# A change to a kernel

A Trainium2 kernel in raw Bass for eight cores. Each change is traced through the code before it is run; then its result is given, and at the end why.

## The inputs

From the reference program:

~~~python
D_MODEL = 1024
BATCH = 8
SEQ = 2048
DEPTH = 2
DEC_BATCH = 128
DEC_SEQ = 8
PAST_LEN = 16384
PAGE_SIZE = 128
LRU_WIDTH = 3 * D_MODEL // 2
LRU_BLOCKS = 8
LRU_BLOCK = LRU_WIDTH // LRU_BLOCKS
LRU_CONV = 4
LRU_C = 8.0
GLA_HEADS = 4
GLA_DK = D_MODEL // (2 * GLA_HEADS)
GLA_DV = D_MODEL // GLA_HEADS
GLA_RANK = 16
GLA_TAU = 16.0
GLA_CHUNK = 64
D_FF = ((8 * D_MODEL // 3 + 127) // 128) * 128
FFN_CONV = 3
NORM_EPS = 1e-6
IN_SIZES = (LRU_WIDTH, LRU_WIDTH, GLA_HEADS * GLA_DK, GLA_HEADS * GLA_DK, GLA_HEADS * GLA_DV,
            GLA_HEADS * GLA_DV, GLA_RANK, D_MODEL, D_MODEL)
N_IN = sum(IN_SIZES)
kernel_name = "hybrid_rglru_gla_convffn_adaln_step"
def setup_inputs(seed: int = 0) -> dict:
    key = jax.random.key(seed)
    ks = iter(jax.random.split(key, 40))
    f32 = jnp.float32
    def nrm(shape, scale=1.0):
        return jax.random.normal(next(ks), shape, f32) * scale
    D = D_MODEL
    a0 = jax.random.uniform(next(ks), (DEPTH, LRU_WIDTH), f32, 0.9, 0.999)
    s = a0 ** (1.0 / LRU_C)
    lam = jnp.log(s) - jnp.log1p(-s)
    return {
        'x_prompt': nrm((BATCH, SEQ, D)),
        'x_sample': nrm((DEC_BATCH, DEC_SEQ, D)),
        'c_prompt': nrm((BATCH, D)),
        'c_sample': nrm((DEC_BATCH, D)),
        'state_lru_h': nrm((DEPTH, DEC_BATCH, LRU_WIDTH)),
        'state_lru_conv': nrm((DEPTH, DEC_BATCH, LRU_CONV - 1, LRU_WIDTH)),
        'state_gla': nrm((DEPTH, DEC_BATCH, GLA_HEADS, GLA_DK, GLA_DV)),
        'state_ffn_conv': nrm((DEPTH, DEC_BATCH, FFN_CONV - 1, D_FF)),
        'ada_w': nrm((DEPTH, D, 6 * D), 0.3 * D ** -0.5),
        'ada_b': nrm((DEPTH, 6 * D), 0.01),
        'norm_mix_g': 1.0 + nrm((DEPTH, D), 0.02),
        'norm_ffn_g': 1.0 + nrm((DEPTH, D), 0.02),
        'w_in': nrm((DEPTH, D, N_IN), D ** -0.5),
        'lru_conv_w': nrm((DEPTH, LRU_CONV, LRU_WIDTH), LRU_CONV ** -0.5),
        'lru_conv_b': nrm((DEPTH, LRU_WIDTH), 0.01),
        'lru_wa': nrm((DEPTH, LRU_BLOCKS, LRU_BLOCK, LRU_BLOCK), LRU_BLOCK ** -0.5),
        'lru_ba': nrm((DEPTH, LRU_WIDTH), 0.01),
        'lru_wx': nrm((DEPTH, LRU_BLOCKS, LRU_BLOCK, LRU_BLOCK), LRU_BLOCK ** -0.5),
        'lru_bx': nrm((DEPTH, LRU_WIDTH), 0.01),
        'lru_lambda': lam,
        'gla_w_lr': nrm((DEPTH, GLA_RANK, GLA_HEADS * GLA_DK), GLA_RANK ** -0.5),
        'gla_b_lr': nrm((DEPTH, GLA_HEADS * GLA_DK), 0.01),
        'gla_norm_g': 1.0 + nrm((DEPTH, GLA_DV), 0.02),
        'w_branch_a': nrm((DEPTH, LRU_WIDTH, D), LRU_WIDTH ** -0.5),
        'w_branch_b': nrm((DEPTH, GLA_HEADS * GLA_DV, D), (GLA_HEADS * GLA_DV) ** -0.5),
        'w_out': nrm((DEPTH, D, D), D ** -0.5),
        'ffn_w_up': nrm((DEPTH, D, 2 * D_FF), D ** -0.5),
        'ffn_conv_w': nrm((DEPTH, FFN_CONV, D_FF), FFN_CONV ** -0.5),
        'ffn_conv_b': nrm((DEPTH, D_FF), 0.01),
        'ffn_w_down': nrm((DEPTH, D_FF, D), D_FF ** -0.5),
        'final_norm_g': 1.0 + nrm((D,), 0.02),
    }
~~~

## The kernel

This version passes the check below. Parts that the changes do not touch are left out, as marked.

~~~python
import numpy as np
from contextlib import ExitStack
import concourse.bass as bass
import concourse.mybir as mybir
from concourse.bass_utils import run_bass_kernel_spmd
F32 = mybir.dt.float32
BF16 = mybir.dt.bfloat16
AF = mybir.ActivationFunctionType
ALU = mybir.AluOpType
MUL, ADD = ALU.mult, ALU.add
NCORES = 8
D = 1024
# ... lines 13 to 18 left out
V_ADAB, V_GMIX, V_GFFN, V_LCW, V_LCB, V_LBA, V_LBX, V_LLAM, V_BLR, V_FCW, V_FCB, V_GFIN, NV = \
    0, 48, 56, 64, 112, 124, 136, 148, 160, 164, 230, 252, 260
GROUPS = [(0, 6, False), (6, 6, False), (12, 4, True)]
NG = len(GROUPS)
NMAX = 768
# ... lines 24 to 27 left out
GN = [768, 768, 640]
# ... lines 29 to 47 left out
    def up(self, *key):
        assert key not in self.now, key
        self.n += self.step
        self.now[key] = self.n
        return self.sem, self.step
    def mark(self, *key):
        self.now[key] = self.n
    def at(self, *key):
        if self.book.final:
            return self.sem, self.known[key]
        return self.sem, self.step
class Ring:
    def __init__(self, tiles):
        self.tiles, self.i, self.free, self.place, self.was = tiles, 0, [None] * len(tiles), {}, {}
    def give(self, key, sig, *done):
        self.give_at(self.i % len(self.tiles), key, sig, *done)
        self.i += 1
    def give_at(self, i, key, sig, *done):
# ... lines 66 to 68 left out
        self.free[i] = (sig, done)
# ... lines 70 to 74 left out
class Banks:
    RANGES = {"X": (0, 1, 2), "L": (3, 4), "G": (5, 6, 7), "H": (3, 5, 6, 7), "all": range(8), "out": range(6), "dn": range(4)}
    def __init__(self, tiles):
        self.tiles, self.free, self.place, self.i = tiles, [None] * len(tiles), {}, {}
    def take(self, name, key, sig, *done):
# ... lines 80 to 82 left out
        return self.take_bank(nums[i % len(nums)], key, sig, *done)
    def take_bank(self, i, key, sig, *done):
        was, self.free[i] = self.free[i], (sig, done)
# ... lines 86 to 106 left out
def program(book):
# ... lines 108 to 112 left out
    dx = [din("x%d" % g, (128, 8, GN[g])) for g in range(NG)]
    dcT = din("cT", (128, 8, 17))
    dvec = din("vec", (2, 128, NV))
# ... lines 116 to 140 left out
    with ExitStack() as ctx:
        def sb(name, shape, dt=F32):
            return ctx.enter_context(nc.sbuf_tensor(name, list(shape), dt))
        def sig(name, step=1):
            return Sig(book, ctx, nc, name, step)
        xTf = sb("xT", (128, 8 * NMAX))
        xT = xTf[:, :].rearrange("p (k n) -> p k n", n=NMAX)
# ... lines 148 to 155 left out
        actT = [U[:, 0:22 * n].rearrange("p (c n) -> p c n", n=n) for n in GN]
        smpT = U[:, 17920:17920 + 1536].bitcast(F32)
        slab_t = [sb("slab%d" % i, (128, 4096), BF16)[:, :] for i in range(5)]
        GF = sb("GF", (128, 16 * WMAX), BF16)
        gf_t = [GF[:, i * 2 * WMAX:(i + 1) * 2 * WMAX].bitcast(F32) for i in range(8)]
        xb_t = [sb("xb%d" % i, (128, WMAX), BF16)[:, :] for i in range(6)]
        kes_t = [sb("kes%d" % i, (128, 512), BF16)[:, :] for i in range(2)]
        atm_t = [sb("atm%d" % i, (128, 512), BF16)[:, :] for i in range(2)]
        ONB = sb("ONB", (128, 3 * 1024), BF16)
        on_t = [ONB[:, i * 1024:(i + 1) * 1024] for i in range(3)]
        QD = [[R2[:, h * n:(h + 1) * n] for h in range(4)] for n in GN]
        KD = [[R2[:, (4 + h) * n:(5 + h) * n] for h in range(4)] for n in GN]
        og1_t, modg_t = GF[:, 0:4096], GF[:, 4096:6144]
        scg_t = [R2[:, i * 2048:(i + 1) * 2048] for i in range(3)]
        l_t = [xTf[:, i * WMAX:(i + 1) * WMAX] for i in range(16)] + \
              [R2[:, 6144 + i * 2 * WMAX:6144 + (i + 1) * 2 * WMAX].bitcast(F32) for i in range(8)]
        kee = sb("kee", (128, 512), BF16)
        km_t = [sb("km%d" % i, (128, 512), BF16)[:, :] for i in range(2)]
        s0f_t = [GF[:, i * 1024:(i + 1) * 1024].bitcast(F32).rearrange("p (s v) -> p s v", v=256) for i in range(4)]
        qdm_t = [GF[:, 4096 + i * 512:4608 + i * 512].rearrange("p (s t) -> p s t", t=32) for i in range(2)]
        os_t = [GF[:, 5120 + i * 512:5632 + i * 512].bitcast(F32) for i in range(2)] + \
               [U[:, 19456 + i * 512:19968 + i * 512].bitcast(F32) for i in range(2)]
        s0b_t = [R2[:, 5120 + i * 512:5120 + (i + 1) * 512].rearrange("p (s v) -> p s v", v=256) for i in range(2)] + \
                [U[:, 20992:21504].rearrange("p (s v) -> p s v", v=256)]
        vec = [sb("vecs%d" % l, (128, NV)) for l in range(2)]
        gn = [sb("gns%d" % l, (128, 256)) for l in range(2)]
        der = [sb("der%d" % l, (128, 52)) for l in range(2)]
        cT = gf_t[1][:, 0:136].rearrange("p (k s) -> p k s", s=17)
        scT = sb("scT", (128, 8, 17), BF16)
        modT = [sb("modT%d" % l, (128, 48, 17)) for l in range(2)]
        A1 = [sb("A1_%d" % l, (128, 8, 17)) for l in range(2)]
        A2 = [sb("A2_%d" % l, (128, 8, 17)) for l in range(2)]
        S32 = [sb("S32_%d" % l, (128, 4, 256)) for l in range(2)]
        Sbf = [sb("Sbf%d" % l, (128, 4, 256), BF16) for l in range(2)]
        HS = [sb("HS%d" % l, (128, 12)) for l in range(2)]
        HH = [[sb("HH%d_%d" % (l, i), (128, 8, 3), BF16) for i in range(2)] for l in range(2)]
        LHo = sb("LHo", (128, 12, 3))
        FHo = sb("FHo", (128, 22, 2))
        identf = gf_t[0][:, 0:128]
        identb = sb("identb", (128, 128), BF16)
        onesb = sb("onesb", (128, 128), BF16)
        maskP = sb("maskP", (128, 128))
        maskS = sb("maskS", (128, 128))
        M16 = sb("M16", (128, 16))
        M4 = sb("M4", (128, 4))
        Rp = sb("Rp", (128, WMAX))
        lrT = sb("lrT", (16, NMAX), BF16)
        wlri = [sb("wlri%d" % l, (128, 8, 16), BF16) for l in range(2)]
        wlr = sb("wlr", (16, 512), BF16)
        lhs_t = smpT[:, 0:192].rearrange("p (c s) -> p c s", s=16)
        lcs_t = smpT[:, 192:768].rearrange("p (c s j) -> p c s j", s=16, j=3)
        ONF = ONB[:, :].bitcast(F32)
        fcs_t = ONF[:, 0:704].rearrange("p (c s j) -> p c s j", s=16, j=2)
        fco_t = ONF[:, 704:1408].rearrange("p (c s j) -> p c s j", s=16, j=2)
        Dt = sb("Dt", (128, 4, 6))
        Ds = sb("Ds", (128, 4, 16))
        hz = sb("hz", (128, 16))
        ssq = sb("ssq", (128, 24))
        junk = sb("junk", (128, 256), BF16)
        warm = sb("warm", (128, 64))
        epsc = sb("epsc", (128, 1))
        banks = Banks([ctx.enter_context(nc.psum_tensor("ps%d" % i, [128, 512], F32))[:, :] for i in range(8)])
# ... lines 218 to 223 stand in the diff
        out_lc, out_fc, out_S, out_p = sig("out_lc", 16), sig("out_fc", 16), sig("out_S", 16), sig("out_p", 16)
        landed = [sig("landed%d" % i, 16) for i in range(5)]
        landed_og, landed_mod = sig("landed_og", 16), sig("landed_mod", 16)
        landed_mg = [sig("landed_mg%d" % i, 16) for i in range(3)]
        s0_in = [sig("s0_in%d" % i, 16) for i in range(4)]
        s0_out = [sig("s0_out%d" % i, 16) for i in range(4)]
        set_act, set_dve = sig("set_act"), sig("set_dve")
        mod_pe, mod_dve = sig("mod_pe"), sig("mod_dve")
        nrm_pe, nrm_act, nrm_dve, halo = sig("nrm_pe"), sig("nrm_act"), sig("nrm_dve"), sig("halo")
        gla_pe, gla_act, gla_dve, gla_pool = sig("gla_pe"), sig("gla_act"), sig("gla_dve"), sig("gla_pool")
        lru_pe, lru_act, lru_dve, lru_pool = sig("lru_pe"), sig("lru_act"), sig("lru_dve"), sig("lru_pool")
        mrg_pe, mrg_act, mrg_dve = sig("mrg_pe"), sig("mrg_act"), sig("mrg_dve")
        prj_pe, prj_dve = sig("prj_pe"), sig("prj_dve")
        ffn_pe, ffn_act, ffn_dve = sig("ffn_pe"), sig("ffn_act"), sig("ffn_dve")
        def smp(g):
            return GROUPS[g][2]
        def ntile(g):
            return GROUPS[g][1] + (1 if smp(g) else 0)
        def unit(u):
            return u // 2, u % 2
        TA = [{2: [0], 3: [1], 4: [2], 5: [3], 6: [4], 7: [5]}] * 2 + [{2: [0], 3: [1], 4: [2], 5: [3]}]
        TN = [{4: [0], 5: [1], 6: [2], 7: [3], 8: [4, 5]}] * 2 + [{4: [0], 5: [1], 6: [2], 7: [3], 8: [4]}]
        GATES = [{6: [0], 7: [1]}] * 2 + [{8: [0, 1]}]
        SH = {3: [0], 4: [1], 5: [2], 6: [3]}
        def og_items(g, u):
            if smp(g):
                return [(4 * (u - 2) + cc, b) for cc in range(4) for b in range(2)] if u in (2, 3) else []
            return [(4 * (u % 2) + cc, u // 2 - 1) for cc in range(4)] if 1 < u < 6 else []
        def mods_br(l, g, u):
            if g or u > 5:
                return []
            places = ["", "g", "gDDBB", "g", "gCCEE", "g"]
            h = (8, 10)[l] + sum(len(s) for s in places[:u])
            return [(h + i, x) for i, x in enumerate(places[u])]
        def tiles_at(g, u):
            return TA[g].get(u, [])
        def next_tile(g, u):
            return TA[g].get(u + 1, [])
        def merge_order():
            return [(0, 0), (1, 0), (0, 1), (1, 1)] + [(m, b) for m in range(2, 8) for b in range(2)]
        def heads_s(g, u):
            return SH.get(u, []) if smp(g) else []
        def up_items():
            first = [(f, b) for b in range(2) for f in range(4)]
            return first + [(f, b) for f in range(4, 22) for b in range(2)]
        def dn_order():
            return [(mo, b) for mo in range(5) for b in range(2)] + [(mo, b) for b in range(2) for mo in range(5, 8)]
        def next_norm(l, g):
            return (1, g, 0) if l == 0 else (1, g, 2)
        slabs = Ring([(slab_t[i], landed[i]) for i in range(5)])
        scgs = Ring([(scg_t[i], landed_mg[i]) for i in range(3)])
        modgs = Ring([(modg_t, landed_mod)])
        mod_at = {}
        gfs = Ring(gf_t)
        xbs = Ring(xb_t)
        kess, atms, ons, kms, qdms = Ring(kes_t), Ring(atm_t), Ring(on_t), Ring(km_t), Ring(qdm_t)
        s0fs = Ring([(s0f_t[i], s0_in[i], s0_out[i]) for i in range(4)])
        s0bs = Ring(s0b_t)
        Ts, Ms, Is, Gs, XCs = Ring(l_t[0:4]), Ring(l_t[4:8]), Ring(l_t[8:12]), Ring(l_t[12:16] + l_t[22:23]), Ring(l_t[16:22])
        xps = Ring([l_t[23][:, 0:192], l_t[23][:, 192:384]])
        def place_norm(l, g, which, order=None, blocks=range(2)):
# ... lines 285 to 398 left out
            for j in range(12):
                for (lm, h) in mods_at("ffn", l, g, j, 12):
                    scgs.give(("mod", lm, h), mod_pe, lm, h)
                    mod_at[(lm, h)] = (scgs, ("mod", lm, h), 0)
            if l == 0:
                place_norm(1, g, 0, dn_order())
            else:
                if g + 1 < NG:
                    place_norm(0, g + 1, 0)
                place_norm(1, g, 2, dn_order())
        for g in range(NG):
            for l in range(2):
                place(l, g)
        def proj(e, out, wv, col0, src, c0, w, kc=8):
            for k in range(kc):
                mm = e.matmul(out[:, :w], lhsT=wv[:, k, col0:col0 + 128], rhs=src[:, k, c0:c0 + w], start=k == 0, stop=k == kc - 1)
            return mm
        def slab(name, l, g):
            if name == "og1" and not smp(g):
                return og1_t, landed_og.at(l, g)
            t, land = slabs.of(name, l, g)
            return t, land.at(name, l, g)
        def pool_setup(e):
            e.memset(identf, 1.0).then_inc(*konst.up("i0"))
            e.wait_ge(*konst.at("i0"))
            e.affine_select(out=identf, in_=identf, pattern=[[1, 128]], compare_op=ALU.is_equal,
                            fill=0.0, base=0, channel_multiplier=-1).then_inc(*konst.up("i1"))
            e.memset(onesb[:], 1.0).then_inc(*konst.up("ones"))
            e.memset(maskP[:], 1.0).then_inc(*konst.up("p0"))
            e.memset(maskS[:], 1.0).then_inc(*konst.up("s0"))
            e.memset(M16[:], 1.0).then_inc(*konst.up("m0"))
            e.memset(Rp[:], 1.0).then_inc(*konst.up("rp0"))
            e.memset(epsc[:], EPS).then_inc(*konst.up("eps"))
            e.wait_ge(*konst.at("eps"))
            e.tensor_copy(out=identb[:], in_=identf).then_inc(*konst.up("ib"))
            e.affine_select(out=maskP[:], in_=maskP[:], pattern=[[1, 128]], compare_op=ALU.is_ge,
                            fill=0.0, base=0, channel_multiplier=-1).then_inc(*konst.up("p1"))
            mS3 = v3(maskS[:], 8)
            e.affine_select(out=mS3, in_=mS3, pattern=[[-8, 16], [0, 8]], compare_op=ALU.is_ge,
                            fill=0.0, base=0, channel_multiplier=1).then_inc(*konst.up("s1"))
            e.affine_select(out=M16[:], in_=M16[:], pattern=[[-8, 16]], compare_op=ALU.is_ge,
                            fill=0.0, base=0, channel_multiplier=1).then_inc(*konst.up("m1"))
            e.memset(v3(Rp[:], 128)[:, :, 0:1], 0.0).then_inc(*konst.up("rp1"))
            e.wait_ge(*konst.at("m1"))
            e.affine_select(out=mS3, in_=mS3, pattern=[[8, 16], [0, 8]], compare_op=ALU.is_ge,
                            fill=0.0, base=7, channel_multiplier=-1).then_inc(*konst.up("s2"))
            e.affine_select(out=M16[:], in_=M16[:], pattern=[[8, 16]], compare_op=ALU.is_ge,
                            fill=0.0, base=7, channel_multiplier=-1).then_inc(*konst.up("m2"))
            e.wait_ge(*konst.at("m2"))
            e.tensor_tensor(out=M4[:], in0=M16[:, 0:4], in1=M16[:, 4:8], op=ADD).then_inc(*konst.up("q1"))
            e.wait_ge(*konst.at("q1"))
            e.tensor_tensor(out=M4[:], in0=M4[:], in1=M16[:, 8:12], op=ADD).then_inc(*konst.up("q2"))
            e.wait_ge(*konst.at("q2"))
            e.tensor_tensor(out=M4[:], in0=M4[:], in1=M16[:, 12:16], op=ADD).then_inc(*konst.up("q3"))
            e.affine_select(out=mS3, in_=mS3, pattern=[[8, 16], [1, 8]], compare_op=ALU.is_ge,
                            fill=0.0, base=0, channel_multiplier=-1).then_inc(*konst.up("s3"))
            for l in range(2):
                e.memset(S32[l][:], 0.0).then_inc(*konst.up("S", l))
                e.memset(Sbf[l][:], 0.0).then_inc(*konst.up("Sb", l))
                e.memset(HS[l][:], 0.0).then_inc(*konst.up("HS", l))
                for i in range(2):
                    e.memset(HH[l][i][:], 0.0).then_inc(*konst.up("HH", l, i))
# ... lines 461 to 483 stand in the diff
                e.tensor_scalar(out=der[l][:, 12:24], in0=der[l][:, 0:12], scalar1=-8.0, scalar2=None, op0=MUL).then_inc(*set_dve.up("m8", l))
                e.tensor_scalar(out=der[l][:, 24:28], in0=vec[l][:, V_BLR:V_BLR + 4], scalar1=-1.0, scalar2=None, op0=MUL)
                e.tensor_scalar(out=der[l][:, 28:40], in0=vec[l][:, V_LBA:V_LBA + 12], scalar1=0.5, scalar2=None, op0=MUL)
                e.tensor_scalar(out=der[l][:, 40:52], in0=vec[l][:, V_LBX:V_LBX + 12], scalar1=0.5, scalar2=None, op0=MUL)
                e.wait_ge(*set_dve.at("m8", l))
                e.tensor_scalar(out=der[l][:, 0:12], in0=der[l][:, 0:12], scalar1=-4.0, scalar2=None, op0=MUL).then_inc(*set_dve.up("der", l))
        def pool_slab(e, name, l, g, src, n):
            t, land = slabs.of(name, l, g)
            wait_if(e, slabs.before(name, l, g))
            e.dma_start(out=t[:, 0:n], in_=src).then_inc(*land.up(name, l, g))
        def pool_mod_first(e):
            for h in (4, 5, 6, 7, 0, 1, 2, 3):
                pool_mod(e, 0, h)
        def pool_mod(e, l, h):
            ring, key, half = mod_at[(l, h)]
            t, land = ring.of(*key)
            if half == 0:
                wait_if(e, ring.before(*key))
            e.dma_start(out=t[:, 2048 * half:2048 * half + 2048], in_=dada[l, h]).then_inc(*land.up("mod", l, h))
        def pe_mod(e, l, h, name="all"):
            pe_mods(e, l, [h], name)
        def pe_mods(e, l, hs, name):
            if hs[0] == 4 and l == 0:
                e.wait_ge(*set_act.at("sc"))
            ps, was = banks.take(name, ("mods", l, hs[0]), mod_dve, l, hs[-1])
            wait_if(e, was)
            for i, h in enumerate(hs):
                ring, key, half = mod_at[(l, h)]
                t, land = ring.of(*key)
                e.wait_ge(*land.at("mod", l, key[2] if ring is not slabs else key[2] + 1))
                wv = slab_k(t[:, 2048 * half:2048 * half + 2048], 8, 256)
                pv = ps[:, 34 * i:34 * i + 34].rearrange("p (m s) -> p m s", s=17)
                mod_in[(l, h)] = pv, hs[-1]
                for mi in range(2):
                    for k in range(8):
                        mm = e.matmul(pv[:, mi, :], lhsT=wv[:, k, mi * 128:(mi + 1) * 128], rhs=scT[:, k, :], start=k == 0, stop=k == 7)
                mm.then_inc(*mod_pe.up(l, h))
        mod_in = {}
        def dve_mod(e, l, h):
            pv, last = mod_in[(l, h)]
            e.wait_ge(*mod_pe.at(l, last))
            e.tensor_tensor(out=modT[l][:, 2 * h:2 * h + 2, :], in0=pv, in1=bc3(vec[l][:, V_ADAB + 2 * h:V_ADAB + 2 * h + 2], 17),
                            op=ADD).then_inc(*mod_dve.up(l, h, "whole"))
            if 8 <= h < 12:
                e.wait_ge(*mod_dve.at(l, h, "whole"))
                e.tensor_scalar(out=modT[l][:, 2 * h:2 * h + 2, :], in0=modT[l][:, 2 * h:2 * h + 2, :], scalar1=0.5, scalar2=None,
                                op0=MUL).then_inc(*mod_dve.up(l, h))
            else:
                mod_dve.mark(l, h)
            if h in (7, 19):
                i = 0 if h == 7 else 1
                At, sc_off, gcol = ((A1[l], 8, V_GMIX), (A2[l], 32, V_GFFN))[i]
                e.wait_ge(*mod_dve.at(l, h))
                e.tensor_scalar(out=At[:], in0=modT[l][:, sc_off:sc_off + 8, :], scalar1=1.0, scalar2=None, op0=ADD).then_inc(*mod_dve.up(l, "one", i))
                e.wait_ge(*mod_dve.at(l, "one", i))
                e.tensor_tensor(out=At[:], in0=At[:], in1=bc3(vec[l][:, gcol:gcol + 8], 17), op=MUL).then_inc(*mod_dve.up(l, "fin", i))
        def sp_x(e, g):
            for k in range(8):
                if k == 0:
# ... lines 543 to 555 stand in the diff
                e.wait_ge(*prj_dve.at(0, g, "dn", mo, b))
                e.dma_start(out=xsc[g][:, mo, c0:c0 + w], in_=xT[:, mo, c0:c0 + w]).then_inc(*st_x.up(g, mo, b))
        def sp_reload_x(e, l, g):
            e.wait_ge(*lru_dve.at(l, g, "yA", 7, 2))
            if l == 1:
                e.wait_ge(*st_x.at(g, 7, 1))
            for k in range(8):
                e.wait_ge(*mrg_dve.at(l, g, "add", max(k - 1, 0), 1))
                e.dma_start(out=xT[:, k, 0:GN[g]], in_=(dx if l == 0 else xsc)[g][:, k, :]).then_inc(*re_x[k].up(l, g))
        def sp_store_y(e, g):
            for b in range(2):
                c0, w = BLOCKS[g][b][0:2]
                for k in range(8):
                    e.wait_ge(*nrm_dve.at(1, g, 2, "y", b, k))
                    e.dma_start(out=oy[g][:, k, c0:c0 + w], in_=xT[:, k, c0:c0 + w]).then_inc(*st_y.up(g, b, k))
        def x_of(l, which, g):
            return x2T if (l, which) == (0, 0) and g > 0 else xT
        def x_ready(l, g, which, k, b):
# ... lines 574 to 580 stand in the diff
            if k == 0:
                done = (nrm_dve, l, g, 2, "y", b, 7) if which == 2 else (nrm_dve, l, g, which, "free", b)
                ss, was = banks.take_bank(bank, ("ss", l, g, which, b), *done)
                wait_if(e, was)
            ss = banks.of("ss", l, g, which, b)
            e.wait_ge(*nrm_act.at(l, g, which, "sq", b, k))
            e.matmul(ss[:, :w], lhsT=onesb[:], rhs=xbs.of("sq", l, g, which, b, k)[:, :w], start=k == 0, stop=k == 7).then_inc(*nrm_pe.up(l, g, which, b, k))
        def act_sq(e, l, g, which, b, k):
            c0, w = BLOCKS[g][b][0:2]
            wait_if(e, xbs.before("sq", l, g, which, b, k))
            e.wait_ge(*x_ready(l, g, which, k, b))
            e.activation(out=xbs.of("sq", l, g, which, b, k)[:, :w], in_=x_of(l, which, g)[:, k, c0:c0 + w],
                         func=AF.Square).then_inc(*nrm_act.up(l, g, which, "sq", b, k))
        def act_rs(e, l, g, which, b):
            w = BLOCKS[g][b][1]
            ss = banks.of("ss", l, g, which, b)
            e.wait_ge(*nrm_pe.at(l, g, which, b, 7))
            e.activation(out=ss[:, :w], in_=ss[:, :w], func=AF.Ln, scale=1.0 / D, bias=epsc[:, 0:1]).then_inc(*nrm_act.up(l, g, which, "ln", b))
            e.wait_ge(*nrm_act.at(l, g, which, "ln", b))
            e.activation(out=ss[:, :w], in_=ss[:, :w], func=AF.Exp, scale=-0.5).then_inc(*nrm_act.up(l, g, which, "rs", b))
        def dve_t(e, l, g, which, b, k):
            At = (A1, A2)[which][l]
            c0, w, pw, sw = BLOCKS[g][b]
            rs = banks.of("ss", l, g, which, b)
            if k == 0:
                if g == 0:
                    e.wait_ge(*mod_dve.at(l, "fin", which))
                e.wait_ge(*nrm_act.at(l, g, which, "rs", b))
            wait_if(e, gfs.before("t", l, g, which, b, k))
            t = e.scalar_tensor_tensor(out=gfs.of("t", l, g, which, b, k)[:, :pw], in0=x_of(l, which, g)[:, k, c0:c0 + pw], scalar=At[:, k, 0:1],
                                       in1=rs[:, :pw], op0=MUL, op1=MUL)
            t.then_inc(*nrm_dve.up(l, g, which, "t", b, k))
            if k == 7:
                if not sw:
                    nrm_dve.mark(l, g, which, "free", b)
                    return
                for k2 in range(8):
                    tmp = gfs.of("ts", l, g, which, k2)
                    t3 = v3(tmp[:, :sw], 8)
                    wait_if(e, gfs.before("ts", l, g, which, k2))
                    op = e.tensor_tensor(out=tmp[:, :sw], in0=x_of(l, which, g)[:, k2, c0 + pw:c0 + w], in1=rs[:, pw:w], op=MUL)
                    op.then_inc(*nrm_dve.up(l, g, which, "ts", k2))
                    if k2 == 7:
                        nrm_dve.mark(l, g, which, "free", b)
                    e.wait_ge(*nrm_dve.at(l, g, which, "ts", k2))
                    e.tensor_tensor(out=t3, in0=t3, in1=bc3(At[:, k2, 1:17], 8), op=MUL).then_inc(*nrm_dve.up(l, g, which, "ta", k2))
                    e.wait_ge(*nrm_dve.at(l, g, which, "ta", k2))
                    e.tensor_tensor(out=v3(hT[:, k2, 3 + c0 + pw:3 + c0 + w], 8), in0=t3, in1=bc3(modT[l][:, 24 * which + k2, 1:17], 8),
                                    op=ADD).then_inc(*nrm_dve.up(l, g, which, "hs", k2))
        def act_h(e, l, g, which, b, k):
            c0, w, pw, sw = BLOCKS[g][b]
            pl, pg, pw_ = (l, g, 0) if which == 1 else (0, g, 1) if l == 1 else (1, g - 1, 1)
            if (b, k) == (1, 0) and 0 <= pg < NG - 1:
                e.wait_ge(*halo.at(pl, pg, pw_, "out"))
            e.wait_ge(*nrm_dve.at(l, g, which, "t", b, k))
            if (l, g, which) == (0, 0, 0):
                e.wait_ge(*mod_dve.at(0, k // 2))
            e.activation(out=hT[:, k, 3 + c0:3 + c0 + pw], in_=gfs.of("t", l, g, which, b, k)[:, :pw], func=AF.Identity,
                         bias=modT[l][:, 24 * which + k, 0:1]).then_inc(*nrm_act.up(l, g, which, "h", b, k))
        def h_ready(e, l, g, which, b):
            e.wait_ge(*nrm_act.at(l, g, which, "h", b, 7))
            if BLOCKS[g][b][3]:
# ... lines 643 to 645 left out
        def dve_y(e, g, b, k):
# ... lines 647 to 650 left out
            xs = xT[:, k, c0:c0 + w]
            e.scalar_tensor_tensor(out=xs, in0=xs, scalar=vec[1][:, V_GFIN + k:V_GFIN + k + 1], in1=rs[:, :w],
                                   op0=MUL, op1=MUL).then_inc(*nrm_dve.up(1, g, 2, "y", b, k))
        def pool_halo(e, l, g, which, *old_done):
# ... lines 655 to 659 left out
            else:
                e.wait_ge(*konst.at("HH", l, which))
# ... lines 662 to 708 left out
        def act_lg(e, l, g, b, h):
# ... lines 710 to 713 left out
            e.activation(out=e1[:, :w], in_=banks.of("lg", l, g, b, h)[:, :w], func=AF.Exp, scale=-1.0, bias=der[l][:, 24 + h:25 + h]).then_inc(*gla_act.up(l, g, "e1", b, h))
# ... lines 715 to 794 left out
        def act_og(e, l, g, items):
            for (c, b) in items:
                c0, w = BLOCKS[g][b][0:2]
                e.wait_ge(*gla_pe.at(l, g, "og", c, b))
                e.activation(out=yBT[g][:, c, c0:c0 + w], in_=banks.of("og", l, g, c, b)[:, :w],
                             func=AF.Silu).then_inc(*gla_act.up(l, g, "og", c, b))
# ... lines 801 to 823 left out
            e.tensor_tensor(out=v3(atms.of(l, g, t)[:, :], 128), in0=v3(banks.of("at", l, g, t), 128), in1=bcm(m[:], 4),
                            op=MUL).then_inc(*gla_dve.up(l, g, "atm", t))
# ... lines 826 to 902 left out
                e.scalar_tensor_tensor(out=on[:, h * 256:(h + 1) * 256], in0=O, scalar=ssq[:, po + 8 + h:po + 9 + h], in1=gn[l][:], op0=MUL, op1=MUL).then_inc(*gla_dve.up(l, g, "on", t, h))
# ... lines 904 to 1049 left out
        def dve_conv(e, l, g, u, chunks=range(3)):
            g3, b = unit(u)
            c0, w, pw, sw = BLOCKS[g][b]
            cw = vec[l][:, V_LCW:V_LCW + 48]
            for ci in chunks:
# ... lines 1055 to 1061 left out
                e.tensor_scalar(out=xc[:, :w], in0=ps[:, 3:3 + w], scalar1=cw[:, 36 + c:37 + c], scalar2=vec[l][:, V_LCB + c:V_LCB + c + 1],
# ... lines 1063 to 1095 left out
        def act_tanh(e, l, g, u):
            g3, b = unit(u)
            w = BLOCKS[g][b][1]
            dr = der[l]
# ... lines 1100 to 1106 left out
        def act_exps(e, l, g, u, after=None):
            g3, b = unit(u)
            w = BLOCKS[g][b][1]
            dr = der[l]
# ... lines 1111 to 1385 left out
        def pe_G(e, l, g, m, name="all"):
# ... lines 1387 to 1407 left out
        def pe_merge(e, l, g):
# ... lines 1409 to 1412 left out
            for (m, b) in merge_order():
# ... lines 1414 to 1417 left out
                PA, was = banks.take("all", ("A", l, g, m, b), mrg_dve, l, g, "A", m, b)
# ... lines 1419 to 1425 left out
                PB, was = banks.take("all", ("B", l, g, m, b), mrg_dve, l, g, "B", m, b)
# ... lines 1427 to 1466 left out
        def dve_resid(e, l, g, name, mo, b, gate_off):
# ... lines 1468 to 1472 left out
            xs = xT[:, mo, c0:c0 + pw]
            op = e.scalar_tensor_tensor(out=xs, in0=ps[:, :pw], scalar=modT[l][:, gate_off + mo, 0:1], in1=xs, op0=MUL, op1=ADD)
            if sw:
                tmp = kes_t[mo % 2][:, 0:2 * sw].bitcast(F32)
                xs = xT[:, mo, c0 + pw:c0 + w]
# ... lines 1478 to 1549 left out
        def pe_up(e, l, g):
            for i, (f, b) in enumerate(up_items()):
# ... lines 1552 to 1558 left out
                UG, was = banks.take("all", ("ug", l, g, f, b), ffn_dve, l, g, "taps", f, b)
                wait_if(e, was)
                proj(e, UG, tiled_view(t, 0, ci, 8), 0, hT, c0 + 1, w + 2).then_inc(*ffn_pe.up(l, g, "ug", f, b))
                UV, was = banks.take("all", ("uv", l, g, f, b), ffn_dve, l, g, "act", f, b)
# ... lines 1563 to 1567 left out
        def act_up(e, l, g):
            items = up_items()
            for i in range(len(items) + 1):
                if i < len(items):
# ... lines 1572 to 1577 left out
                    e.activation(out=cv[:, :w], in_=ps[:, 2:2 + w], func=AF.Identity, scale=vec[l][:, V_FCW + 44 + f:V_FCW + 45 + f],
                                 bias=vec[l][:, V_FCB + f:V_FCB + f + 1]).then_inc(*ffn_act.up(l, g, "tap", f, b))
# ... lines 1580 to 1588 left out
                if i > 0:
# ... lines 1590 to 1593 left out
                    e.activation(out=cv[:, :w], in_=cv[:, :w], func=AF.Silu).then_inc(*ffn_act.up(l, g, "silu", f, b))
        def dve_up(e, l, g):
            items = up_items()
            cw = vec[l][:, V_FCW:V_FCW + 66]
# ... lines 1598 to 1674 left out
                for b in range(2):
                    act_sq(e, *nn, b, mo)
                if ahead and mo < 4:
                    for i in range(4):
                        act_h(e, 0, g + 1, 0, mo // 2, 4 * (mo % 2) + i)
            for mo in range(5, 8):
                act_sq(e, *nn, 0, mo)
            act_sq(e, *nn, 1, 5)
            act_rs(e, *nn, 0)
            if l == 0:
                for k in range(4):
                    act_h(e, *nn, 0, k)
            act_sq(e, *nn, 1, 6)
            if l == 0:
                for k in range(4, 8):
                    act_h(e, *nn, 0, k)
            act_sq(e, *nn, 1, 7)
        def dve_dn(e, l, g):
            ahead = l == 1 and g + 1 < NG
            for mo in range(5):
                for b in range(2):
                    dve_resid(e, l, g, "dn", mo, b, 40)
                if ahead and mo < 4:
                    for i in range(4):
                        dve_t(e, 0, g + 1, 0, mo // 2, 4 * (mo % 2) + i)
                if mo < 3:
                    for (lm, h) in mods_at("ffn", l, g, 9 + mo, 12):
                        dve_mod(e, lm, h)
            for mo in range(5, 8):
                dve_resid(e, l, g, "dn", mo, 0, 40)
            dve_resid(e, l, g, "dn", 5, 1, 40)
            for i in range(2):
                for k in range(4):
                    if l == 0:
                        dve_t(e, 1, g, 0, 0, 4 * i + k)
                    else:
                        dve_y(e, g, 0, 4 * i + k)
                dve_resid(e, l, g, "dn", 6 + i, 1, 40)
        def sp_ffn_in(e, l, g):
            if smp(g):
                e.wait_ge(*gla_pe.at(l, g, "yt", ntile(g) - 1))
                e.dma_start(out=ONF[:, 0:704], in_=dfc[l].rearrange("p c s j -> p (c s j)")).then_inc(*in_fc.up(l))
        def sp_ffn_out(e, l, g):
            if smp(g):
                e.wait_ge(*ffn_act.at(l, g, "fc", 21))
                e.dma_start(out=ofcs[l], in_=fco_t).then_inc(*out_fc.up(l))
                e.wait_ge(*ffn_dve.at(l, g, "taps", 21, 1))
                e.dma_start(out=ofcp[l], in_=FHo[:]).then_inc(*out_p.up("fc", l))
        def run_pe(e):
            e.wait_ge(*konst.at("all"))
            for h in (4, 5, 6, 7):
                pe_mod(e, 0, h)
            for k in range(8):
                pe_ss(e, 0, 0, 0, 0, k, 4)
            for h in (0, 1, 2, 3):
                pe_mod(e, 0, h)
            for g in range(NG):
                for l in range(2):
                    pe_branches(e, l, g)
                    pe_merge(e, l, g)
                    pe_out(e, l, g)
                    pe_up(e, l, g)
# ... lines 1737 to 1748 stand in the diff
                    act_merge(e, l, g)
                    act_out(e, l, g)
                    act_up(e, l, g)
# ... lines 1752 to 1764 stand in the diff
                    dve_merge(e, l, g)
                    dve_out(e, l, g)
                    dve_up(e, l, g)
                    dve_dn(e, l, g)
            for k in range(8):
                dve_y(e, NG - 1, 1, k)
        def pool_rs(e, g):
            if smp(g):
                e.wait_ge(*gla_dve.at(1, g - 1, "cum", 1, 3))
                e.memset(Rp[:, 256:384], 1.0).then_inc(*halo.up("R1"))
                e.wait_ge(*halo.at("R1"))
                e.memset(v3(Rp[:, 256:384], 8)[:, :, 0:1], 0.0).then_inc(*halo.up("Rs"))
        def pool_wlr(e, l, g):
            if (l, g) != (0, 0):
                pl, pg = (0, g) if l == 1 else (1, g - 1)
                e.wait_ge(*gla_pe.at(pl, pg, "lg", 1, 3))
            e.dma_start(out=wlr[:], in_=dwlr[l]).then_inc(*in_wlr.up(l, g))
        def run_pool(e):
            pool_setup(e)
            pool_mod_first(e)
            for l in range(2):
                e.dma_start(out=wlri[l][:], in_=dwlri[l].rearrange("p (k n) -> p k n", n=16)).then_inc(*in_lri.up(l))
            pool_wlr(e, 0, 0)
            pool_halo(e, 0, 0, 0)
            for name, src, n in (("xl0", dwxl[0, 0], 3968), ("q", dwqv[0, 0], 4096), ("k", dwqv[0, 1], 4096),
                                 ("gl0", dwgl[0, 0], 3968), ("v0", dwqv[0, 2], 4096)):
                pool_slab(e, name, 0, 0, src, n)
            pool_halo_keep(e, 0, 0, 0)
            for g in range(NG):
                for l in range(2):
                    pool_branches(e, l, g)
                    pool_merge(e, l, g)
                    if (l, g) != (1, NG - 1):
                        pool_wlr(e, *((1, g) if l == 0 else (0, g + 1)))
                    if l == 1 and g + 1 < NG:
# ... lines 1800 to 1805 stand in the diff
            for g in range(NG):
                for l in range(2):
                    if smp(g):
                        if l == 1:
                            e.wait_ge(*out_lc.at("c", 0))
                        else:
                            e.wait_ge(*prj_pe.at(1, g - 1, "out", 7, 1))
                        e.dma_start(out=smpT[:, 0:192], in_=dlh[l].rearrange("p c s -> p (c s)")).then_inc(*in_lc.up("lh", l))
                        e.dma_start(out=smpT[:, 192:768], in_=dlc[l].rearrange("p c s j -> p (c s j)")).then_inc(*in_lc.up("lc", l))
                        sp_sample(e, l, g)
                    sp_reload_x(e, l, g)
                    sp_branches_out(e, l, g)
                    sp_ffn_in(e, l, g)
                    if l == 1 and g + 1 < NG:
                        sp_x(e, g + 1)
                    sp_ffn_out(e, l, g)
                    if l == 0:
                        sp_store_x(e, g)
                sp_store_y(e, g)
            e.wait_ge(*st_y.at(NG - 1, 1, 7))
            for q in range(4, 8):
                for l in range(2):
                    e.wait_ge(*s0fs.of(l, 3, q)[2].at(l, 3, q))
            e.wait_ge(*out_lc.at("c", 1))
            e.wait_ge(*out_fc.at(1))
            e.wait_ge(*out_S.at(1, 3))
            e.wait_ge(*out_p.at("fc", 1))
        block = ctx.enter_context(nc.Block())
        @block.tensor
        def _(e):
            run_pe(e)
        @block.scalar
        def _(e):
            run_act(e)
        @block.vector
        def _(e):
            run_dve(e)
        @block.gpsimd
        def _(e):
            run_pool(e)
        @block.sync
        def _(e):
            run_sp(e)
    return nc
def build_nc():
    book = Book()
    program(book)
    book.final = True
    return program(book)
_CACHE = {}
def _fm(a, nchunks):
    a = np.asarray(a)
    lead = a.shape[:-1]
    a = a.reshape(lead + (nchunks, 128))
    nd = a.ndim
    perm = (nd - 1, nd - 2) + tuple(range(nd - 2))
    return np.ascontiguousarray(a.transpose(perm))
def kernel(x_prompt, x_sample, c_prompt, c_sample, state_lru_h, state_lru_conv, state_gla, state_ffn_conv,
           ada_w, ada_b, norm_mix_g, norm_ffn_g, w_in, lru_conv_w, lru_conv_b, lru_wa, lru_ba, lru_wx, lru_bx,
           lru_lambda, gla_w_lr, gla_b_lr, gla_norm_g, w_branch_a, w_branch_b, w_out, ffn_w_up, ffn_conv_w,
           ffn_conv_b, ffn_w_down, final_norm_g):
    f32 = np.float32
# ... lines 1868 to 1870 left out
    vec = np.zeros((2, 128, NV), f32)
    for l in range(2):
        vec[l, :, V_ADAB:V_ADAB + 48] = np.asarray(ada_b[l], f32).reshape(48, 128).T
        vec[l, :, V_GMIX:V_GMIX + 8] = np.asarray(norm_mix_g[l], f32).reshape(8, 128).T
        vec[l, :, V_GFFN:V_GFFN + 8] = np.asarray(norm_ffn_g[l], f32).reshape(8, 128).T
        vec[l, :, V_LCW:V_LCW + 48] = np.asarray(lru_conv_w[l], f32).reshape(4, 12, 128).transpose(2, 0, 1).reshape(128, 48)
        vec[l, :, V_LCB:V_LCB + 12] = np.asarray(lru_conv_b[l], f32).reshape(12, 128).T
        vec[l, :, V_LBA:V_LBA + 12] = np.asarray(lru_ba[l], f32).reshape(12, 128).T
        vec[l, :, V_LBX:V_LBX + 12] = np.asarray(lru_bx[l], f32).reshape(12, 128).T
        vec[l, :, V_LLAM:V_LLAM + 12] = np.asarray(lru_lambda[l], f32).reshape(12, 128).T
        vec[l, :, V_BLR:V_BLR + 4] = np.asarray(gla_b_lr[l], f32).reshape(4, 128).T
        vec[l, :, V_FCW:V_FCW + 66] = np.asarray(ffn_conv_w[l], f32).reshape(3, 22, 128).transpose(2, 0, 1).reshape(128, 66)
        vec[l, :, V_FCB:V_FCB + 22] = np.asarray(ffn_conv_b[l], f32).reshape(22, 128).T
        vec[l, :, V_GFIN:V_GFIN + 8] = np.asarray(final_norm_g, f32).reshape(8, 128).T
# ... lines 1885 to 1910 left out
    up = retile(ffn_w_up).reshape(2, 22, 2, 128, 1024).transpose(0, 1, 3, 2, 4)
# ... lines 1912 to 1914 left out
    shared = {
        "vec": vec, "gn": gnb,
# ... lines 1917 to 1930 left out
    for c in range(NCORES):
# ... lines 1932 to 1941 left out
        m["cT"] = _fm(call, 8)
# ... lines 1943 to 1977 left out
~~~

## The check

Each version is built for the chip and then run in the instruction-level simulator with its race detector on. The run must end, and the outputs must be finite and agree with the reference within bounds. A version can fail by a data race, a semaphore race, a deadlock, NaN or inf, wrong values, a read of memory that it has not written, or a refusal by the build. The simulator fills memory that was never written with NaN and refuses most reads of bytes that still belong to an earlier tile. The race detector takes semaphore waits and drains, with what follows from them, as order. Queue order serves between TensorE's matmuls and transposes, except in the row-tile case below; on another engine it does not order a compute instruction's write after an earlier compute instruction's read, whatever the distance. It also counts as data races, when nothing orders them, two engines on one PSUM bank and 32-partition quadrant, reads included; two matmuls from different row tiles of one tiling mode into one bank and quadrant; and two Pool instructions in which different Q7 cores both read or both write the same 16 partitions, the cores being counted from each operand's start partition. A wait on an engine's compute instruction covers its earlier compute instructions. Most reads of SBUF or PSUM bytes last written under another tensor's name are refused, padding included.

## Change 1, to the kernel above

~~~diff
--- before.py
+++ after.py
@@ -218,6 +218,7 @@
         konst = sig("konst")
         in_vec, in_c, in_lri, in_wlr = sig("in_vec", 16), sig("in_c", 16), sig("in_lri", 16), sig("in_wlr", 16)
         in_x = [sig("in_x%d" % k, 16) for k in range(8)]
+        in_xb = [sig("in_xb%d" % k, 16) for k in range(8)]
         re_x = [sig("re_x%d" % k, 16) for k in range(8)]
         st_x, st_y = sig("st_x", 16), sig("st_y", 16)
         in_lc, in_fc = sig("in_lc", 16), sig("in_fc", 16)
@@ -461,23 +462,22 @@
             e.wait_ge(*konst.at("HH", 1, 1))
             e.memset(warm[:], 0.0).then_inc(*konst.up("all"))
         def sp_setup(e):
-            e.dma_start(out=cT, in_=dcT).then_inc(*in_c.up("c"))
             for l in range(2):
-                e.dma_start(out=vec[l][:], in_=dvec[l]).then_inc(*in_vec.up("vec", l))
+                if l == 1:
+                    e.dma_start(out=vec[l][:], in_=dvec[l]).then_inc(*in_vec.up("vec", l))
                 e.dma_start(out=gn[l][:], in_=dgn[l]).then_inc(*in_vec.up("gn", l))
+        def act_c(e):
+            e.wait_ge(*konst.at("all"))
+            e.wait_ge(*in_c.at("vec"))
+            e.activation(out=scT[:], in_=cT, func=AF.Silu).then_inc(*set_act.up("sc"))
         def act_setup(e):
-            e.wait_ge(*konst.at("all"))
-            e.wait_ge(*in_c.at("c"))
-            e.activation(out=scT[:], in_=cT, func=AF.Silu).then_inc(*set_act.up("sc"))
             e.wait_ge(*in_vec.at("gn", 1))
             for l in range(2):
                 e.activation(out=der[l][:, 0:12], in_=vec[l][:, V_LLAM:V_LLAM + 12], func=AF.Exp, scale=-1.0).then_inc(*set_act.up("exp", l))
             for l in range(2):
                 e.wait_ge(*set_act.at("exp", l))
                 e.activation(out=der[l][:, 0:12], in_=der[l][:, 0:12], func=AF.Ln, bias=1.0).then_inc(*set_act.up("ln", l))
-            e.wait_ge(*set_dve.at("der", 1))
         def dve_setup(e):
-            e.wait_ge(*konst.at("all"))
             e.wait_ge(*in_vec.at("gn", 1))
             for l in range(2):
                 e.wait_ge(*set_act.at("ln", l))
@@ -543,13 +543,16 @@
                     e.wait_ge(*prj_pe.at(1, g - 1, "out", 7, 1))
                 e.dma_start(out=x2T[:, k, 0:GN[g]], in_=dx[g][:, k, :]).then_inc(*in_x[k].up(g, 0))
                 in_x[k].mark(g, 1)
+        def sp_c(e):
+            e.dma_start(out=cT, in_=dcT).then_inc(*in_c.up("c"))
+            e.dma_start(out=vec[0][:], in_=dvec[0]).then_inc(*in_c.up("vec"))
         def sp_x_first(e, b):
             c0, w = BLOCKS[0][b][0:2]
             if b == 1:
                 t, land = slabs.of("mod", 0, 2)
                 e.wait_ge(*land.at("mod", 0, 3))
             for k in range(8):
-                e.dma_start(out=xT[:, k, c0:c0 + w], in_=dx[0][:, k, c0:c0 + w]).then_inc(*in_x[k].up(0, b))
+                e.dma_start(out=xT[:, k, c0:c0 + w], in_=dx[0][:, k, c0:c0 + w]).then_inc(*(in_xb if b else in_x)[k].up(0, b))
         def sp_store_x(e, g):
             for (mo, b) in dn_order():
                 c0, w = BLOCKS[g][b][0:2]
@@ -574,7 +577,7 @@
             if which == 1:
                 return prj_dve.at(l, g, "out", k, b)
             if which == 0 and l == 0:
-                return in_x[k].at(g, b)
+                return (in_xb if (g, b) == (0, 1) else in_x)[k].at(g, b)
             return prj_dve.at(0 if which == 0 else 1, g, "dn", k, b)
         def pe_ss(e, l, g, which, b, k, bank):
             w = BLOCKS[g][b][1]
@@ -1737,12 +1740,14 @@
                     pe_dn(e, l, g)
             pe_ss(e, 1, NG - 1, 2, 1, 7, 4)
         def run_act(e):
-            act_setup(e)
+            act_c(e)
             for k in range(8):
                 act_sq(e, 0, 0, 0, 0, k)
             act_rs(e, 0, 0, 0, 0)
+            act_setup(e)
             for k in range(8):
                 act_h(e, 0, 0, 0, 0, k)
+            e.wait_ge(*set_dve.at("der", 1))
             for g in range(NG):
                 for l in range(2):
                     act_branches(e, l, g)
@@ -1752,13 +1757,15 @@
                     act_dn(e, l, g)
             act_rs(e, 1, NG - 1, 2, 1)
         def run_dve(e):
-            dve_setup(e)
+            e.wait_ge(*konst.at("all"))
+            e.wait_ge(*in_c.at("vec"))
             for h in (4, 5, 6, 7):
                 dve_mod(e, 0, h)
             for k in range(8):
                 dve_t(e, 0, 0, 0, 0, k)
             for h in (0, 1, 2, 3):
                 dve_mod(e, 0, h)
+            dve_setup(e)
             for g in range(NG):
                 for l in range(2):
                     dve_branches(e, l, g)
@@ -1800,6 +1807,7 @@
                         pool_rs(e, g + 1)
                     pool_ffn(e, l, g)
         def run_sp(e):
+            sp_c(e)
             sp_x_first(e, 0)
             sp_setup(e)
             sp_x_first(e, 1)
~~~

### Trace

1. The hunks, in order.
- Hunk 1 adds eight semaphores `in_xb[k]`, step 16.
- Hunk 2: `sp_setup` loses the `cT` and `vec[0]` loads, keeping `gn[0]`, `vec[1]`, `gn[1]` on `in_vec`. New `act_c` holds the Silu into `scT`, waiting on `in_c.at("vec")`. `act_setup` loses that part and its final wait on `set_dve` "der". `dve_setup` loses the `konst` wait.
- Hunk 3: new `sp_c` loads `cT` and `vec[0]`, both on `in_c`; `sp_x_first(e, 1)` increments `in_xb`.
- Hunk 4: `x_ready` returns `in_xb[k].at(0, 1)` for group 0, block 1.
- Hunk 5: `run_act` order becomes `act_c`, eight `act_sq`, `act_rs`, `act_setup`, eight `act_h`, wait on "der".
- Hunk 6: `run_dve` opens with waits on `konst` "all" and `in_c` "vec"; `dve_setup` moves behind the second `dve_mod` loop.
- Hunk 7: `run_sp` calls `sp_c` first.

2. `in_c`. `up("c")` gives 16, `up("vec")` gives 32. Can a wait be met by a mixture of the two DMAs? The Trainium skill, "DMA: Bandwidth & Descriptors", warns that with two DMAs in flight on one semaphore an intermediate count says nothing about which landed. The old wait `in_c.at("c")` is removed. Both new waits are `in_c.at("vec")` = 32, the full total, met only when both have landed. No other printed use of `in_c` exists.

3. `in_vec`. Counts: `gn[0]` 16, `vec[1]` 32, `gn[1]` 48. Both waits are `in_vec.at("gn", 1)` = 48, again the total. The key ("vec", 0) is gone; no printed line asks for it.

4. `in_x` and `in_xb`. Now `in_x[k]`: (0,0)=16; `sp_x` gives (1,0)=(1,1)=32 and (2,0)=(2,1)=48. `in_xb[k]`: (0,1)=16 only. Is the wait at 16 ordered before the increment to 32? `sp_x(e, 1)` is issued after `sp_reload_x(e, 1, 0)`, which waits on `lru_dve.at(1, 0, "yA", 7, 2)`, far downstream of ACT's first `act_sq`. The removed key (0,1) of `in_x` is read in print only by `x_ready`, which is redirected. Semaphore count: the printed list gives about 67, plus 8 makes 75, against the 256 on the core, of which some are reserved.

5. Readers of `vec[0]`, now signalled by `in_c`. DVE: `dve_mod(e, 0, 4)` reads `vec[0][:, V_ADAB + 8:V_ADAB + 10]`; `e.wait_ge(*in_c.at("vec"))` heads `run_dve`. ACT: `act_setup` reads `vec[0][:, V_LLAM:...]` after `act_c`'s wait at 32. Readers of `vec[1]` and `gn`: ACT waits 48 in `act_setup`; DVE waits 48 in `dve_setup`, before `dve_branches`. The early DVE calls are all layer 0 and touch neither. Every read has its landing wait.

6. `cT` is `gf_t[1][:, 0:136]`, and its load now starts first, with no wait. Does Pool touch those bytes? `pool_setup` writes `identf = gf_t[0][:, 0:128]`, a different slice of `GF`. Who overwrites `gf_t[1]`? `dve_t` writes a `gfs` slot after waiting `mod_dve.at(0, "fin", 0)`; `dve_mod` waits `mod_pe`, and `pe_mods` has `e.wait_ge(*set_act.at("sc"))` for h=4, so the Silu read of `cT` is complete. `identf`'s last read is covered by `konst` "all", which DVE still waits on. `act_c` keeps that wait too, covering `epsc` for `act_rs`.

7. Deadlock. ACT: `act_c`, `act_sq` ×8 (need `in_x[k]` 16), `act_rs` needs `nrm_pe` k=7, which PE issues after `pe_mod` 4..7. Those need `set_act` "sc" and landed slabs; DVE's first waits are only `konst` and `in_c`. `dve_t` needs `nrm_act` "rs". `act_setup` needs only SP's loads and itself. `act_h` k needs "t" k and `mod_dve.at(0, k // 2)`. DVE runs eight `dve_t`, then `dve_mod` 0..3; the eight "t" tiles against the eight `gf_t` slots and that DVE order are unchanged, and `place_norm` is left out. `dve_setup` needs `set_act` "ln", issued before `act_h`. ACT's wait on "der" comes after `act_h` 7, and `dve_setup` depends on nothing ACT does later. No cycle forms.

8. `set_act` counts: sc=1, exp 2 and 3, ln 4 and 5, one engine, same order. `set_dve`: m8(0)=1, der(0)=2, m8(1)=3, der(1)=4.

9. `der`. ACT: Exp writes `der[l][:, 0:12]`, waits "exp", Ln in place. DVE waits "ln", writes 12:24 from 0:12, writes 24:52, waits "m8", rewrites 0:12. ACT readers (`act_lg` with `der[l][:, 24 + h:25 + h]`, `act_tanh`, `act_exps`) come after `e.wait_ge(*set_dve.at("der", 1))` = 4, which covers the earlier unsignalled DVE writes. `act_h` between them reads `gfs` and `modT`, not `der`. Could DVE read `der` right after `dve_setup` with no wait? Before, `dve_mod` and `dve_t` self-waits stood in between. No printed DVE line reads `der` outside setup; `dve_branches` is left out.

10. Waits lost to the first ACT instructions. Before, `act_sq` (0,0,0,0,k) ran after `in_vec` 64 and "der". It reads `xT` under `x_ready` and writes an `xbs` slot under `xbs.before`; neither now depends on those waits. `act_rs` reads PSUM bank 4 after `nrm_pe`. Can DVE be on bank 4 at that time? `pe_ss` uses `take_bank(4, ...)` with `wait_if(e, was)`, and later takers wait on `nrm_dve` "free". The first mods take banks by the unchanged PE sequence. `act_setup` now overlaps `dve_t`, touching only `vec` and `der` in SBUF, which `dve_t` does not write.

11. DVE's read of `xT` in `dve_t` block 0 follows "rs", which follows all eight `act_sq` through `nrm_pe` k=7, hence the landing of every k. For block 1 the same chain runs through `in_xb[k]` = 16, one DMA per semaphore. `sp_x_first(e, 1)` keeps its wait on the mod slab. Table switches on ACT (Silu, Square, Ln, Exp) are placed by the compiler, as the Trainium skill, "ScalarE: Activation LUTs", states.

12. No memory is added, no operand changes shape or engine, and no arithmetic changes. No fault was found in the printed lines. The riskiest new access is DVE's read of `vec[0]` in `dve_mod(e, 0, 4)` without the old `in_vec` wait, closed by `e.wait_ge(*in_c.at("vec"))` at the total 32; next is ACT's read of `der`, closed by the moved wait on "der". The version should pass; the remaining risk is a race on `der` in the omitted DVE lines.

Verdict before the run: it passes the check (chance of passing: 87 in 100).

### Result

The version passed the check. It also gave the right result on a Trainium2 chip.

## Why change 1 passed

A near version failed with a semaphore race:

~~~text
SemaphoreRace: SP (I-39580) increments semaphore 105:in_x0 from 16 to 32 and is not ordered after Activation (I-21624)'s wait for it >= 16, which can be met by SP (I-39568) (incremented it to 16) and also by this update: on hardware the wait may pass after either.
~~~

From that version to this one:

~~~diff
--- before.py
+++ after.py
@@ -219,4 +219,5 @@
         in_vec, in_c, in_lri, in_wlr = sig("in_vec", 16), sig("in_c", 16), sig("in_lri", 16), sig("in_wlr", 16)
         in_x = [sig("in_x%d" % k, 16) for k in range(8)]
+        in_xb = [sig("in_xb%d" % k, 16) for k in range(8)]
         re_x = [sig("re_x%d" % k, 16) for k in range(8)]
         st_x, st_y = sig("st_x", 16), sig("st_y", 16)
@@ -552,5 +553,5 @@
                 e.wait_ge(*land.at("mod", 0, 3))
             for k in range(8):
-                e.dma_start(out=xT[:, k, c0:c0 + w], in_=dx[0][:, k, c0:c0 + w]).then_inc(*in_x[k].up(0, b))
+                e.dma_start(out=xT[:, k, c0:c0 + w], in_=dx[0][:, k, c0:c0 + w]).then_inc(*(in_xb if b else in_x)[k].up(0, b))
         def sp_store_x(e, g):
             for (mo, b) in dn_order():
@@ -577,5 +578,5 @@
                 return prj_dve.at(l, g, "out", k, b)
             if which == 0 and l == 0:
-                return in_x[k].at(g, b)
+                return (in_xb if (g, b) == (0, 1) else in_x)[k].at(g, b)
             return prj_dve.at(0 if which == 0 else 1, g, "dn", k, b)
         def pe_ss(e, l, g, which, b, k, bank):
~~~

The most fragile place is the landing signal of the first `x` loads. `sp_x_first(e, 0)` and `sp_x_first(e, 1)` each issue one DMA per `k`. In the near version both increment `in_x[k]`, to 16 and then 32. That matches the message: `in_x0` goes from 16 to 32 with no order after Activation's wait for >= 16, likely the `x_ready` wait in `act_sq` for block 0, `k` = 0.

The deciding rule comes from the message: a wait that one increment meets, and that a later increment, ordered neither after the wait nor after the increment it counted, can meet too, is refused, unless the waiter's earlier waits already prove it met. The Trainium skill, "DMA: Bandwidth & Descriptors", agrees: with two DMAs in flight on one semaphore, the later one's engine completions can fill the count early.

The kernel before the change shared `in_x[k]` too. Its only printed guard was `e.wait_ge(*land.at("mod", 0, 3))`, a wait on a Pool load that the near version keeps; before the change, ACT also reached its first `act_sq` only after its waits on `in_vec` and "der". Why the check accepted the shared semaphore there and not in the near version is not settled by the printed lines.

This version increments `(in_xb if b else in_x)[k]` and `x_ready` returns `(in_xb if (g, b) == (0, 1) else in_x)[k].at(g, b)`. Each wait at 16 then has one DMA. The next increment of `in_x[k]`, 16 to 32 in `sp_x(e, 1)`, follows `sp_reload_x`'s wait on `lru_dve.at(l, g, "yA", 7, 2)`.

The trace in hindsight. Step 4 decided it, with step 11: one DMA per semaphore at 16, and the 16 to 32 increment ordered late. It never asked what a shared `in_x[k]` would risk, and step 12 ranked `vec[0]` first.

Step 4's "about 67, plus 8 makes 75" is false: the printed list has 71, and 8 more make 79, still under the 256 on the core, of which some are reserved.

Steps 7 and 9 rested on left-out `place_norm` and `dve_branches`; step 11's block 1 chain was assumed from left-out lines, and step 10 closed its bank question on the "unchanged PE sequence". The pass settles step 12's doubt: the detector found no race on `der`.

To carry over. When a change reorders start-up loads and waits, list every DMA that increments each semaphore and check that, for a wait below the running total, the next increment is ordered after the wait or after the increments it counts, or that the waiter's earlier waits already prove it met, or that each DMA in flight has its own semaphore.
